# Two-layer hybrid transformer with spatial gating, memory and forget-gate attention

A Trainium2 kernel in Tile, and a series of changes to it. Each change is traced through the code, then its result is given.

The kernel carries 512 tokens of width 1024 through two layers, keeping the residual stream `h` in SBUF with features on partitions. The fp32 operands of the large products are split into an F32R `hi` and `lo` part, and `mm3` adds three TensorE products per block in PSUM; ScalarE and VectorE evacuate, GpSimd helps with sums and masks, and most weights arrive by DMA through `prepared`. Layer 0 mixes by a gated spatial unit and memory attention, layer 1 by causal attention with forget gates and memory attention; `attend` interleaves the logits of one head with the transposes and value products of the previous one. Tags with a fixed number of buffers recycle the tiles: a tile takes a slot at its first write and returns it after its last reader, and the semaphores between engines are derived from those reads and writes.

## The inputs

The reference program's inputs, by name, type and shape:

~~~text
x: float32 [1, 512, 1024]
mem: float32 [1, 256, 1024]
ln_mix_pre: float32 [2, 1024]
ln_mix_post: float32 [2, 1024]
ln_ffn_pre: float32 [2, 1024]
ln_ffn_post: float32 [2, 1024]
ln_mem: float32 [2, 1024]
w_mem_kv: float32 [2, 1024, 512]
w_out: float32 [2, 1024, 1024]
w_ffn_gate: float32 [2, 1024, 2816]
w_ffn_up: float32 [2, 1024, 2816]
w_ffn_down: float32 [2, 2816, 1024]
w_in_a: float32 [1, 1024, 1792]
w_spatial: float32 [1, 6, 128, 128]
b_spatial: float32 [1, 6, 128]
ln_v_g: float32 [1, 768]
ln_v_b: float32 [1, 768]
ln_shared: float32 [1024]
w_shared_kv: float32 [1024, 1548]
b_forget: float32 [12]
w_in_b: float32 [1, 1024, 1024]
~~~

## The kernel

This version passes the check below.

~~~python
from contextlib import ExitStack
import concourse.bass as bass
import concourse.tile as tile
from concourse import mybir
from concourse._compat import with_exitstack
F32 = mybir.dt.float32
F32R = mybir.dt.float32r
AF = mybir.ActivationFunctionType
ALU = mybir.AluOpType
AX = mybir.AxisListType
PSUM = bass.MemoryType.PSUM
P = 128
T = 512
D = 1024
KT = 8
TB = T // P
NMEM = 256
MAIN = 768
NG = 6
HID = 22
HEADS = 12
MH = 4
RMS_EPS = 1e-6
LN_EPS = 1e-5
NEG = -1.0e30
G_MIX_PRE, G_MIX_POST, G_FFN_PRE, G_FFN_POST, G_MEM, G_SHARED = 0, 2, 4, 6, 8, 10
HALVES = ((0, 256), (256, 512))
FULL = (0, 512)
ORDER = (6, 7, 0, 1, 2, 3, 4, 5)
@with_exitstack
def hybrid(ctx: ExitStack, tc: tile.TileContext, i: dict, out: bass.AP):
    nc = tc.nc
    cp = ctx.enter_context(tc.tile_pool(name="const", bufs=1))
    ap = ctx.enter_context(tc.tile_pool(name="acts", bufs=32))
    yp = ctx.enter_context(tc.tile_pool(name="plain", bufs=12))
    tp = ctx.enter_context(tc.tile_pool(name="temps", bufs=4))
    wp = ctx.enter_context(tc.tile_pool(name="weights", bufs=4))
    sp = ctx.enter_context(tc.tile_pool(name="small", bufs=8))
    pp = ctx.enter_context(tc.tile_pool(name="psum", bufs=3, space=PSUM))
    n_of = {}
    last_load = [None]
    def name(s):
        n_of[s] = n_of.get(s, 0) + 1
        return f"{s}_{n_of[s]}"
    def act(s, dt=F32R, shape=(P, T)):
        return ap.tile(list(shape), dt, tag="a", name=name(s))
    def plain(s, shape=(P, T), dt=F32):
        return yp.tile(list(shape), dt, tag="y", name=name(s))
    def prob(s, shape=(P, T)):
        return tp.tile(list(shape), F32, tag="p", name=name(s), bufs=6)
    def temp(s, shape=(P, T), tag="t", bufs=4, dt=F32):
        return tp.tile(list(shape), dt, tag=tag, name=name(s), bufs=bufs)
    def small(s, n=4, dt=F32):
        return sp.tile([P, n], dt, tag=f"s{n}", name=name(s))
    def ps(tag, shape=(P, T), s="ps"):
        return pp.tile(list(shape), F32, tag=tag, name=name(s), bufs=2 if tag == "tr" else 3)
    V, A, PE, G = nc.vector, nc.scalar, nc.tensor, nc.gpsimd
    gains = cp.tile([P, 11 * 8 + 8], F32, name="gains")
    nc.scalar.dma_start(gains, i["gains"])
    def gain(block, k):
        c = block * KT + k
        return gains[:, c : c + 1]
    ident = cp.tile([P, P], F32, name="ident")
    tmp = temp("ones")
    V.memset(tmp, 1.0)
    G.affine_select(out=ident, in_=tmp[:, :P], pattern=[[1, P]], compare_op=ALU.is_equal,
                    fill=0.0, base=0, channel_multiplier=-1)
    tri = cp.tile([P, T], F32R, name="tri")
    G.affine_select(out=tri, in_=tmp, pattern=[[1, T]], compare_op=ALU.is_ge,
                    fill=0.0, base=0, channel_multiplier=-1)
    ident_r = cp.tile([P, P], F32R, name="ident_r")
    V.tensor_copy(ident_r, ident)
    neg_f = temp("neg_f")
    V.memset(neg_f, 0.0)
    G.affine_select(out=neg_f[:, :P], in_=neg_f[:, :P], pattern=[[-1, P]], compare_op=ALU.is_ge,
                    fill=NEG, base=0, channel_multiplier=1)
    neg = cp.tile([P, P], F32R, name="neg")
    V.tensor_copy(neg, neg_f[:, :P])
    avg = cp.tile([P, 1], F32, name="avg")
    V.memset(avg, 1.0 / D)
    mhalf = cp.tile([P, 4], F32, name="mhalf")
    V.memset(mhalf, -0.5)
    def prepared(src, shape, eng=None):
        kt, w = shape
        n = kt * w
        raw = wp.tile([P, 1024], F32, tag="raw", name=name("raw"), bufs=2)
        dst = raw[:, :n].rearrange("p (a b) -> p a b", a=src.shape[1]) if len(src.shape) == 3 else raw[:, :n]
        last_load[0] = nc.sync.dma_start(dst, src)
        return weight_parts(raw, shape, eng)
    def weight_parts(raw, shape, eng=None):
        kt, w = shape
        n = kt * w
        hi = wp.tile([P, 1024], F32R, tag="hi", name=name("whi"))
        lo = wp.tile([P, 1024], F32R, tag="lo", name=name("wlo"))
        A.copy(hi[:, :n], raw[:, :n])
        (eng or V).tensor_sub(lo[:, :n], raw[:, :n], hi[:, :n])
        return [(hi[:, d : d + w], lo[:, d : d + w]) for d in range(0, n, w)]
    def mm3(o, w, x, start, stop):
        PE.matmul(o, w[0], x[0], start=start, stop=False)
        PE.matmul(o, w[0], x[1], start=False, stop=False)
        PE.matmul(o, w[1], x[0], start=False, stop=stop)
    def group(ws, xs, cols, tags, nk=KT, order=None, what="ps"):
        c0, c1 = cols
        outs = [ps(t, (P, c1 - c0), s=what) for t in tags]
        order = order or range(nk)
        for n, k in enumerate(order):
            for w, o in zip(ws, outs):
                mm3(o, w[k], (xs[k][0][:, c0:c1], xs[k][1][:, c0:c1]), n == 0, n == nk - 1)
        return outs
    def later(src_dst):
        with tc.issue_after(last_load[0].ins):
            for dst, src in src_dst:
                nc.sync.dma_start(dst, src)
    def split(src, hi, lo):
        A.copy(hi, src)
        V.tensor_sub(lo, src, hi)
    def scaled_parts(src, g, hi, lo):
        A.activation(hi, src, AF.Copy, scale=g)
        V.scalar_tensor_tensor(out=lo, in0=src, scalar=g, in1=hi, op0=ALU.mult, op1=ALU.subtract)
    def mean_cols(acc, tbs, st):
        for tb in tbs:
            PE.matmul(st[:, tb : tb + 1], acc[:, tb * P : (tb + 1) * P], avg, start=True, stop=True)
    def broadcast(r4, tbs, o, c0):
        for tb in tbs:
            PE.matmul(o[:, tb * P - c0 : (tb + 1) * P - c0], r4[:, tb : tb + 1].to_broadcast([P, P]),
                      ident, start=True, stop=True)
    def rsqrt(dst, src, n):
        G.tensor_tensor(out=dst, in0=src, in1=mhalf[:, :n], op=ALU.pow)
    class Norm:
        def __init__(self, s, width=T):
            self.acc = tp.tile([P, width], F32, tag="acc", name=name(f"acc_{s}"), bufs=2)
            self.r4 = small("r4")
            self.seen = {}
        def add(self, src, cols, eng=None):
            c0, c1 = cols
            if cols not in self.seen:
                self.seen[cols] = True
                A.activation(self.acc[:, c0:c1], src, AF.Square)
            else:
                sq = temp("sq", (P, 256), "sq", 3)
                A.activation(sq[:, : c1 - c0], src, AF.Square)
                (eng or G).tensor_add(self.acc[:, c0:c1], self.acc[:, c0:c1], sq[:, : c1 - c0])
        def finish(self, cols, extra=None):
            c0, c1 = cols
            tbs = range(c0 // P, c1 // P)
            t0, t1 = c0 // P, c1 // P
            st = ps("tr", (P, 4), s="st")
            mean_cols(self.acc, tbs, st)
            v = small("var")
            if extra is not None:
                e2 = small("e2")
                V.tensor_mul(e2[:, t0:t1], extra[:, t0:t1], extra[:, t0:t1])
                V.tensor_mul(v[:, t0:t1], st[:, t0:t1], e2[:, t0:t1])
                V.tensor_scalar_add(v[:, t0:t1], v[:, t0:t1], RMS_EPS)
            else:
                V.tensor_scalar_add(v[:, t0:t1], st[:, t0:t1], RMS_EPS)
            rsqrt(self.r4[:, t0:t1], v[:, t0:t1], t1 - t0)
            if extra is not None:
                V.tensor_mul(self.r4[:, t0:t1], self.r4[:, t0:t1], extra[:, t0:t1])
        def spread(self, cols, dst=None):
            c0, c1 = cols
            rb = ps("tr", (P, c1 - c0), s="rb")
            broadcast(self.r4, range(c0 // P, c1 // P), rb, c0)
            if dst is None:
                return rb
            V.tensor_copy(dst[:, c0:c1], rb)
    h = cp.tile([P, KT, T], F32, name="h")
    rbc = cp.tile([P, T], F32, name="rbc")
    def normed_parts(block, k, cols, hi, lo):
        c0, c1 = cols
        scaled_parts(h[:, k, c0:c1], gain(block, k), hi[:, c0:c1], lo[:, c0:c1])
    def parts(s):
        return [(act(f"{s}hi"), act(f"{s}lo")) for _ in range(KT)]
    mem_kv = []
    rmem = cp.tile([P, NMEM], F32, name="rmem")
    r4m = cp.tile([P, 2], F32, name="r4m")
    def load_mem():
        tiles = [plain("mem", (P, 2, NMEM)) for _ in range(KT // 2)]
        later([(t, i["mem"][:, 2 * k2 : 2 * k2 + 2, :]) for k2, t in enumerate(tiles)])
        return [tiles[k // 2][:, k % 2, :] for k in range(KT)]
    def mem_stats(memt):
        nm = Norm("mem", NMEM)
        for k in range(KT):
            nm.add(memt[k], (0, NMEM))
        nm.finish((0, NMEM))
        nm.spread((0, NMEM), rmem)
        V.tensor_copy(r4m, nm.r4[:, :2])
    def mem_project(layer, memt):
        xs = []
        for k in range(KT):
            t = act("mparts", shape=(P, 2, NMEM))
            scaled_parts(memt[k], gain(G_MEM + layer, k), t[:, 0, :], t[:, 1, :])
            xs.append((t[:, 0, :], t[:, 1, :]))
        keys = []
        for m in range(2):
            w = prepared(i["w_mem_k"][layer, m], (KT, P))
            [o] = group([w], xs, (0, NMEM), ["mm"])
            kf = temp("memk", (P, NMEM))
            V.tensor_mul(kf, o, rmem)
            hi = cp.tile([P, NMEM], F32R, tag=f"memk_hi{m}", name=f"memk_hi{layer}{m}")
            lo = cp.tile([P, NMEM], F32R, tag=f"memk_lo{m}", name=f"memk_lo{layer}{m}")
            split(kf, hi, lo)
            keys.append((hi, lo))
        vals = []
        ws = [prepared(i["w_mem_v"][layer, kh], (4, 256)) for kh in range(2)]
        for mt in range(2):
            o = ps("mm", (P, 256), s="memv")
            for k in range(KT):
                w = ws[k // 4][k % 4]
                mm3(o, (xs[k][0][:, mt * P : (mt + 1) * P], xs[k][1][:, mt * P : (mt + 1) * P]),
                    w, k == 0, k == KT - 1)
            vf = temp("memv", (P, 256))
            V.tensor_scalar_mul(vf, o, r4m[:, mt : mt + 1])
            hi = cp.tile([P, 2, 192], F32R, tag=f"memv_hi{mt}", name=f"memv_hi{layer}{mt}")
            lo = cp.tile([P, 2, 192], F32R, tag=f"memv_lo{mt}", name=f"memv_lo{layer}{mt}")
            value_parts(vf.rearrange("p (a b) -> p a b", a=2), hi, lo)
            vals.append((hi, lo))
        return keys, vals
    def value_parts(src, hi, lo):
        G.memset(hi[:, :, 64:128].bitcast(F32), 0.0)
        G.memset(lo[:, :, 64:128].bitcast(F32), 0.0)
        for j in range(2):
            s = src[:, :, j * 64 : (j + 1) * 64]
            a, b = hi[:, :, j * 128 : j * 128 + 64], lo[:, :, j * 128 : j * 128 + 64]
            A.copy(a, s)
            V.tensor_sub(b, s, a)
    def store(src, mixed, m):
        mixed[m] = act("mixedhi"), act("mixedlo")
        split(src, *mixed[m])
    class Softmax:
        def __init__(self):
            self.nmx, self.sm = small("nmx"), small("sm")
            self.p, self.tr = {}, {}
        def weigh(self, tb, lg, p):
            c = slice(tb, tb + 1)
            V.reduce_max(out=self.nmx[:, c], in_=lg, axis=AX.X, negate=True)
            A.activation(p, lg, AF.Exp, bias=self.nmx[:, c], accum_out=self.sm[:, c])
            self.p[tb] = p
        def norm(self, tb):
            c, p = slice(tb, tb + 1), self.p[tb]
            V.reciprocal(self.sm[:, c], self.sm[:, c])
            V.tensor_scalar_mul(p, p, self.sm[:, c])
        def turn(self, n, pieces):
            tr = ps("tr", s="tr")
            hi, lo = temp("pT", dt=F32R), temp("pT", dt=F32R)
            for at, src in enumerate(pieces):
                PE.transpose(tr[:, at * P : (at + 1) * P], src, ident)
            w = len(pieces) * P
            split(tr[:, :w], hi[:, :w], lo[:, :w])
            self.tr[n] = hi, lo
    class MemHead(Softmax):
        def __init__(self, layer, pr, j, q, shared, dst):
            super().__init__()
            self.kv, self.pr, self.j, self.q, self.shared, self.dst = mem_kv[layer], pr, j, q[pr], shared, dst
            self.blocks = (0, 1)
        def logits(self, tb):
            if tb % 2:
                self.two = prob("mp", (P, 2, NMEM))
            lg = ps("lg", (P, NMEM), s="mlg")
            r, c = slice(64 * self.j, 64 * self.j + 64), slice(tb * P, (tb + 1) * P)
            q, k = self.q, self.kv[0][self.pr]
            mm3(lg, (q[0][r, c], q[1][r, c]), (k[0][r, :], k[1][r, :]), True, True)
            self.weigh(tb, lg, self.two[:, tb % 2, :])
        def transpose(self, b):
            self.turn(b, [self.p[tb][:, b * P : (b + 1) * P] for tb in range(TB)])
        def values(self, b):
            if self.j == 0 and b == 0:
                self.shared.append(ps("lg", s="mo"))
            v = self.kv[1][b]
            c = slice(64 * self.j, 64 * self.j + 128)
            mm3(self.shared[0], (v[0][:, self.pr, c], v[1][:, self.pr, c]), self.tr[b],
                (self.j, b) == (0, 0), (self.j, b) == (1, 1))
            if (self.j, b) == (1, 1):
                store(self.shared[0], self.dst, 6 + self.pr)
    class FoxHead(Softmax):
        TURNS = ((0,), (1, 3), (2,))
        def __init__(self, pr, j, shared, pad, cL, cR, dst):
            super().__init__()
            self.pr, self.j, self.shared, self.pad, self.cL, self.cR, self.dst = pr, j, shared, pad, cL, cR, dst
            self.blocks = (0, 1, 2)
        def logits(self, tb):
            q, kk = self.shared["qk"]
            n_h = 2 * self.pr + self.j
            r = slice(64 * self.j, 64 * self.j + 64)
            p0, t3 = 32 * (n_h % 4), n_h // 4
            n = (tb + 1) * P
            c = slice(tb * P, n)
            lg = ps("mm" if tb == 0 else "lg", s="lg")
            PE.matmul(lg[:, :n], q[0][r, c], kk[0][r, :n], start=True, stop=False)
            PE.matmul(lg[:, :n], q[0][r, c], kk[1][r, :n], start=False, stop=False)
            PE.matmul(lg[:, :n], q[1][r, c], kk[0][r, :n], start=False, stop=False)
            PE.matmul(lg[:, :n], self.cL[t3][p0 : p0 + 12, c], self.cR[p0 : p0 + 12, :n], start=False,
                      stop=False, tile_position=(p0, 0))
            PE.matmul(lg[:, c], ident_r, neg, start=False, stop=True)
            if tb:
                self.room = prob("p")
            if tb == 2:
                self.beside = self.room
            at = 384 if tb == 0 else 0
            self.weigh(tb, lg[:, :n], (self.beside if tb == 0 else self.room)[:, at : at + n])
        def transpose(self, b):
            self.turn(b, [self.p[tb][:, sb * P : (sb + 1) * P] for sb in self.TURNS[b] for tb in range(sb, TB)])
        def values(self, b):
            if self.j == 0 and b == 0:
                self.shared["o"] = ps("mm", s="o")
            o, at = self.shared["o"], 0
            c = slice(64 * self.j, 64 * self.j + 128)
            for sb in self.TURNS[b]:
                n = T - sb * P
                x = tuple(t[:, at : at + n] for t in self.tr[b])
                mm3(o[:, sb * P :], (self.pad[0][:, sb, c], self.pad[1][:, sb, c]), x,
                    (self.j, sb) == (0, 0), (self.j, sb) == (1, 2))
                at += n
            if (self.j, b) == (1, 2):
                store(o, self.dst, self.pr)
    def attend(heads, before={}):
        prev = None
        for n, u in enumerate(list(heads) + [None]):
            if n in before:
                before[n]()
            r = prev
            for what in ("T0", "S3", "T1", "S2", "N3", "S1", "N2", "V0", "S0", "N1", "T2", "V1", "N0", "V2"):
                x = int(what[1])
                if what[0] in "SN":
                    if u:
                        (u.logits if what[0] == "S" else u.norm)(x)
                elif r and x in r.blocks:
                    (r.transpose if what[0] == "T" else r.values)(x)
            prev = u
    def mem_heads(layer, q, mixed):
        heads = []
        for pr in range(2):
            shared = []
            heads += [MemHead(layer, pr, j, q, shared, mixed) for j in range(2)]
        return heads
    def layer_a():
        a = parts("a")
        pre = Norm("x")
        wq = []
        for k in range(KT):
            nc.sync.dma_start(h[:, k, :], i["x"][:, k, :])
            normed_parts(G_MIX_PRE, k, FULL, *a[k])
            for c0, c1 in HALVES:
                pre.add(h[:, k, c0:c1], (c0, c1))
            if k in (1, 5):
                wq.append(prepared(i["w_a_q"][len(wq)], (KT, P)))
        for cols in HALVES:
            pre.finish(cols)
            pre.spread(cols, rbc)
        with tc.tile_pool(name="sgu", bufs=1) as lp:
            lng = lp.tile([P, MAIN], F32, name="lng")
            lnb = lp.tile([P, MAIN], F32, name="lnb")
            bsp = lp.tile([P, NG, P], F32, name="bsp")
            q = [scaled_queries(group([w], a, FULL, ["mm"])[0], rbc) for w in wq]
            memt = load_mem()
            mem_stats(memt)
            mem_kv.append(mem_project(0, memt))
            mixed = [None] * KT
            attend(mem_heads(0, q, mixed))
            vg = {}
            for j in range(3):
                ws = [prepared(i["w_a_v"][j, kh], (4, 256)) for kh in range(2)]
                for tp2 in range(2):
                    o = ps("mm", (P, 2, 256), s="v")
                    vt = plain("vg", (P, 2, 256))
                    for n in range(2):
                        c = slice((2 * tp2 + n) * P, (2 * tp2 + n + 1) * P)
                        for k in range(KT):
                            w = ws[k // 4][k % 4]
                            mm3(o[:, n, :], (a[k][0][:, c], a[k][1][:, c]), w, k == 0, k == KT - 1)
                        tk = 2 * tp2 + n
                        A.activation(vt[:, n, :], o[:, n, :], AF.Gelu_apprx_tanh,
                                     scale=pre.r4[:, tk : tk + 1])
                    vg[j, tp2] = vt
            later([(lng, i["ln_v_g"].partition_broadcast(P)), (lnb, i["ln_v_b"].partition_broadcast(P)),
                   (bsp.rearrange("p a b -> p (a b)"), i["b_sp"].partition_broadcast(P))])
            us = []
            for m in range(NG):
                w = prepared(i["w_a_u"][m], (KT, P))
                [o] = group([w], a, FULL, ["mm"])
                us.append(plain("u"))
                V.tensor_mul(us[m], o, rbc)
                A.activation(us[m], us[m], AF.Gelu_apprx_tanh)
            wsf = wp.tile([P, 1024], F32, tag="raw", name="wsf", bufs=2)
            later([(wsf[:, :MAIN].rearrange("p (a b) -> p a b", a=NG), i["w_sp"])])
            G.affine_select(out=wsf[:, :MAIN].rearrange("p (a b) -> p a b", a=NG),
                            in_=wsf[:, :MAIN].rearrange("p (a b) -> p a b", a=NG), pattern=[[0, NG], [1, P]],
                            compare_op=ALU.is_ge, fill=0.0, base=0, channel_multiplier=-1)
            ws = weight_parts(wsf, (NG, P))
            mv = lp.tile([P, TB, 2], F32, name="mv")
            for tk in range(TB):
                st = sp.tile([P, 3, 6], F32, tag="bn", name=name("bn"))
                for j in range(3):
                    V.bn_stats(out=st[:, j, :], in_=vg[j, tk // 2][:, tk % 2, :])
                V.bn_aggr(out=mv[:, tk, :], in_=st)
            rv = small("rv")
            V.tensor_scalar_add(rv, mv[:, :, 1], LN_EPS)
            rsqrt(rv, rv, 4)
            vp = {}
            for j in range(3):
                c = slice(j * 256, (j + 1) * 256)
                for tp2 in range(2):
                    vt = vg[j, tp2]
                    for n in range(2):
                        tk = 2 * tp2 + n
                        V.tensor_scalar(out=vt[:, n, :], in0=vt[:, n, :], scalar1=mv[:, tk, 0:1],
                                        scalar2=rv[:, tk : tk + 1], op0=ALU.subtract, op1=ALU.mult)
                    V.tensor_mul(vt, vt, lng[:, c].unsqueeze(1).to_broadcast([P, 2, 256]))
                    V.tensor_add(vt, vt, lnb[:, c].unsqueeze(1).to_broadcast([P, 2, 256]))
                    hi, lo = act("vhi", shape=(P, 2, 256)), act("vlo", shape=(P, 2, 256))
                    split(vt, hi, lo)
                    vp[j, tp2] = (hi, lo)
            for g in range(NG):
                o = ps("mm", (P, TB, P), s="s")
                for tk in range(TB):
                    hi, lo = vp[g // 2, tk // 2]
                    c = slice((g % 2) * P, (g % 2 + 1) * P)
                    mm3(o[:, tk, :], (hi[:, tk % 2, c], lo[:, tk % 2, c]), ws[g],
                        True, True)
                t = temp("s", (P, TB, P))
                V.tensor_add(t, o, bsp[:, g, :].unsqueeze(1).to_broadcast([P, TB, P]))
                t2 = temp("sgu")
                V.tensor_mul(t2, t.rearrange("p a b -> p (a b)"), us[g])
                store(t2, mixed, g)
        return mixed
    def scaled_queries(o, r):
        f = temp("q")
        V.scalar_tensor_tensor(out=f, in0=o, scalar=0.125, in1=r, op0=ALU.mult, op1=ALU.mult)
        hi, lo = act("qhi"), act("qlo")
        split(f, hi, lo)
        return hi, lo
    def residual(ys, norm, cols, post, pre, xs, extra=None, last=False):
        c0, c1 = cols
        norm.finish(cols, extra)
        rb = norm.spread(cols)
        for k in range(KT):
            t = temp("upd", (P, 256), "upd", 3)
            V.scalar_tensor_tensor(out=t[:, : c1 - c0], in0=ys[k][:, c0:c1], scalar=gain(post, k), in1=rb,
                                   op0=ALU.mult, op1=ALU.mult)
            V.tensor_add(h[:, k, c0:c1], h[:, k, c0:c1], t[:, : c1 - c0])
            if last:
                nc.sync.dma_start(out[:, k, c0:c1], h[:, k, c0:c1])
            else:
                normed_parts(pre, k, cols, *xs[k])
    def next_norm(norm, cols, dst):
        c0, c1 = cols
        for k in range(KT):
            norm.add(h[:, k, c0:c1], cols)
        norm.finish(cols)
        norm.spread(cols, dst)
    def halves(xs, weights, nk, order, evac):
        ws = [weights(m) for m in range(4, KT)]
        for cols in HALVES:
            for m, w in enumerate(ws, 4):
                [o] = group([w], xs, cols, ["mm" if m % 2 else "lg"], nk, order)
                evac(m, o, cols)
    def mix_out(layer, mixed):
        norm = Norm(f"mix{layer}")
        ys = [plain("y") for _ in range(KT)]
        def evac(m, o, cols):
            c0, c1 = cols
            V.tensor_copy(ys[m][:, c0:c1], o)
            norm.add(o, cols, V)
        def weights(m):
            return prepared(i["w_out"][layer, m], (KT, P))
        for m in range(4):
            [o] = group([weights(m)], mixed, FULL, ["mm" if m % 2 else "lg"], order=ORDER)
            V.tensor_copy(ys[m], o)
            for c0, c1 in HALVES:
                norm.add(ys[m][:, c0:c1], (c0, c1))
        halves(mixed, weights, KT, ORDER, evac)
        return norm, ys
    def boundary(norm, ys, post, extra, pre, nnorm, dst, lead):
        xs = parts("xs")
        run = lead(xs)
        for cols in HALVES:
            residual(ys, norm, cols, post, pre, xs, extra)
            c0, c1 = cols
            for k in range(KT):
                nnorm.add(h[:, k, c0:c1], cols)
            nnorm.finish(cols)
            nnorm.spread(cols, dst)
            run(cols)
        return xs
    def feed_forward(layer, mix_norm, mix_ys, extra=None):
        nnorm = Norm(f"pre{layer}")
        norm = Norm(f"ffn{layer}")
        rb = rbc
        groups = ((0, 8), (8, 16), (16, 22))
        def hidden(gate, up, f, cols):
            c0, c1 = cols
            n = c1 - c0
            gr = temp("gr")
            V.tensor_mul(gr[:, :n], gate, rb[:, c0:c1])
            s = temp("silu")
            A.activation(s[:, :n], gr[:, :n], AF.Silu)
            ff = temp("f")
            V.tensor_mul(ff[:, :n], up, s[:, :n])
            split(ff[:, :n], f[0][:, c0:c1], f[1][:, c0:c1])
        def blocks(m, eng=None):
            return [prepared(i[n][layer, m], (KT, P), eng) for n in ("w_gate", "w_up")]
        fs = []
        def lead(xs):
            fs.extend((act("fhi"), act("flo")) for _ in range(2))
            ws = blocks(0) + blocks(1, G)
            def run(cols):
                outs = group(ws, xs, cols, ["mm", "lg"] * 2)
                for m in range(2):
                    hidden(outs[2 * m], outs[2 * m + 1], fs[m], cols)
            return run
        a = boundary(mix_norm, mix_ys, G_MIX_POST + layer, None, G_FFN_PRE + layer, nnorm, rb, lead)
        ys = [plain("y") for _ in range(KT)]
        for gi, (k0, k1) in enumerate(groups):
            for m in range(k0 + len(fs), k1):
                fs.append((act("fhi"), act("flo")))
                outs = [group([w], a, FULL, [t])[0] for w, t in zip(blocks(m), ("mm", "lg"))]
                hidden(*outs, fs[-1], FULL)
            nk = k1 - k0
            final = gi == len(groups) - 1
            if final and extra:
                extra()
            def down(m):
                return prepared(i["w_down"][layer, m][:, k0:k1, :], (nk, P))
            def evac(m, o, cols):
                y = ys[m][:, cols[0] : cols[1]]
                if gi == 0:
                    A.copy(y, o)
                else:
                    V.tensor_add(y, o, y)
            for m in range(4 if final else KT):
                [o] = group([down(m)], fs, FULL, ["mm" if m % 2 else "lg"], nk)
                evac(m, o, FULL)
                if final:
                    for c0, c1 in HALVES:
                        norm.add(ys[m][:, c0:c1], (c0, c1))
            def last_evac(m, o, cols):
                evac(m, o, cols)
                norm.add(ys[m][:, cols[0] : cols[1]], cols, V)
            if final:
                halves(fs, down, nk, None, last_evac)
            fs = []
        return norm, ys, nnorm.r4
    def layer_b(norm, ys, extra, fp):
        bnorm = Norm("b")
        r4b = bnorm.r4
        qm = [(act("qhi"), act("qlo")) for _ in range(2)]
        qs = [plain("q") for _ in range(6)]
        def queries(m, o, cols):
            c0, c1 = cols
            f = qs[m] if m < 6 else temp("q")
            V.scalar_tensor_tensor(out=f[:, c0:c1], in0=o, scalar=0.125, in1=rbc[:, c0:c1],
                                   op0=ALU.mult, op1=ALU.mult)
            if m >= 6:
                split(f[:, c0:c1], qm[m - 6][0][:, c0:c1], qm[m - 6][1][:, c0:c1])
        def lead(xs):
            first = (6, 7, 0, 1)
            ws = [prepared(i["w_b_q"][m], (KT, P), G if m < 6 else None) for m in first]
            def run(cols):
                for m, o in zip(first, group(ws, xs, cols, ["mm", "lg"] * 2)):
                    queries(m, o, cols)
            return run
        a = boundary(norm, ys, G_FFN_POST, extra, G_MIX_PRE + 1, bnorm, rbc, lead)
        for m in range(2, 6):
            [o] = group([prepared(i["w_b_q"][m], (KT, P))], a, FULL, ["mm" if m % 2 else "lg"])
            queries(m, o, FULL)
        mixed = [None] * KT
        padded = [[fp.tile([P, TB, 192], F32R, name=f"pad{n}{x}") for x in range(2)] for n in range(2)]
        for t in padded[0] + padded[1]:
            G.memset(t[:, :, 64:128].bitcast(F32), 0.0)
        s_act = parts("s")
        for k in range(KT):
            normed_parts(G_SHARED, k, FULL, *s_act[k])
        attend(mem_heads(1, qm, mixed))
        wf = wp.tile([P, KT, HEADS], F32, tag="wf", name="wf", bufs=1)
        wfh = wp.tile([P, KT, HEADS], F32R, tag="wfh", name="wfh", bufs=1)
        wfl = wp.tile([P, KT, HEADS], F32R, tag="wfl", name="wfl", bufs=1)
        later([(wf, i["w_f"])])
        split(wf, wfh, wfl)
        o = ps("mm", s="f")
        for k in range(KT):
            mm3(o[:HEADS, :], (wfh[:, k, :], wfl[:, k, :]), s_act[k], k == 0, k == KT - 1)
        zr = plain("zr")
        V.tensor_copy(zr[:HEADS, :], o[:HEADS, :])
        zt = ps("tr", (P, TB, HEADS), s="zt")
        for tb in range(TB):
            PE.transpose(zt[:, tb, :], zr[:HEADS, tb * P : (tb + 1) * P], ident[:HEADS, :HEADS])
        bf = cp.tile([P, HEADS], F32, name="bf")
        later([(bf, i["b_f"].partition_broadcast(P))])
        def fsmall(s, dt=F32):
            return sp.tile([P, TB, HEADS], dt, tag="fs", name=name(s), bufs=10)
        z = fsmall("z")
        for tb in range(TB):
            V.scalar_tensor_tensor(out=z[:, tb, :], in0=zt[:, tb, :], scalar=r4b[:, tb : tb + 1], in1=bf,
                                   op0=ALU.mult, op1=ALU.add)
        az, e, w1, l1, c1_ = fsmall("az"), fsmall("e"), fsmall("w1"), fsmall("l1"), fsmall("c1")
        A.activation(az, z, AF.Abs)
        A.activation(e, az, AF.Exp, scale=-1.0)
        V.tensor_scalar_add(w1, e, 1.0)
        A.activation(l1, w1, AF.Ln)
        V.scalar_tensor_tensor(out=c1_, in0=w1, scalar=-1.0, in1=e, op0=ALU.add, op1=ALU.subtract)
        V.reciprocal(w1, w1)
        V.tensor_mul(c1_, c1_, w1)
        V.tensor_sub(l1, l1, c1_)
        lf = fsmall("lf")
        V.scalar_tensor_tensor(out=lf, in0=z, scalar=0.0, in1=l1, op0=ALU.min, op1=ALU.subtract)
        lfh, lfl = fsmall("lfh", F32R), fsmall("lfl", F32R)
        split(lf, lfh, lfl)
        cs = ps("mm", s="cs")
        for tb in range(TB):
            n = T - tb * P
            for part in (lfh, lfl):
                PE.matmul(cs[:HEADS, tb * P :], part[:, tb, :], tri[:, :n],
                          start=(tb == 0 and part is lfh), stop=(tb == TB - 1 and part is lfl))
        ch, cl, nh, nl = (plain(s, dt=F32R) for s in ("ch", "cl", "nh", "nl"))
        A.copy(ch[:HEADS, :], cs[:HEADS, :])
        V.tensor_sub(cl[:HEADS, :], cs[:HEADS, :], ch[:HEADS, :])
        A.activation(nh[:HEADS, :], cs[:HEADS, :], AF.Copy, scale=-1.0)
        V.scalar_tensor_tensor(out=nl[:HEADS, :], in0=cs[:HEADS, :], scalar=-1.0, in1=nh[:HEADS, :],
                               op0=ALU.mult, op1=ALU.subtract)
        cL, cR, one = [act("cL") for _ in range(3)], act("cR"), act("one")
        V.memset(cR.bitcast(F32), 1.0)
        V.memset(one.bitcast(F32), 1.0)
        for t3 in range(3):
            G.memset(cL[t3].bitcast(F32), 0.0)
            own = slice(4 * t3, 4 * t3 + 4)
            for row, src in enumerate((one, one, ch, cl)):
                nc.sync.dma_start(cL[t3][4 * t3 + row :: 32, :].bitcast(F32), src[own, :].bitcast(F32))
            for row, src in enumerate((nh, nl)):
                nc.sync.dma_start(cR[4 * t3 + row :: 32, :].bitcast(F32), src[own, :].bitcast(F32))
        keys, vals = [], {}
        for m in range(6):
            keys.append(act("k", F32))
            [o] = group([prepared(i["w_k"][m], (KT, P))], s_act, FULL, ["mm"])
            V.tensor_mul(keys[m], o, rbc)
        for j in range(3):
            ws = [prepared(i["w_v"][j, kh], (4, 256)) for kh in range(2)]
            for t2 in range(2):
                vf = plain("vf", (P, 2, 256))
                for n in range(2):
                    tk = 2 * t2 + n
                    o = ps("mm", (P, 256), s="v")
                    c = slice(tk * P, (tk + 1) * P)
                    for k in range(KT):
                        mm3(o, (s_act[k][0][:, c], s_act[k][1][:, c]), ws[k // 4][k % 4], k == 0, k == KT - 1)
                    V.tensor_scalar_mul(vf[:, n, :], o, r4b[:, tk : tk + 1])
                vals[j, t2] = vf
        heads, before = [], {}
        for pr in range(6):
            shared, pad = {}, padded[pr % 2]
            before[max(len(heads) - 1, 0)] = lambda pr=pr, shared=shared, pad=pad: pair_parts(pr, shared, pad)
            heads += [FoxHead(pr, j, shared, pad, cL, cR, mixed) for j in range(2)]
        def pair_parts(pr, shared, pad):
            q, kk = [(act("hi"), act("lo")) for _ in range(2)]
            split(qs[pr], *q)
            split(keys[pr], *kk)
            for t2 in range(2):
                src = vals[pr // 2, t2][:, :, (pr % 2) * P : (pr % 2 + 1) * P]
                for x in range(2):
                    a, b = (t[:, 2 * t2 : 2 * t2 + 2, 128 * x : 128 * x + 64] for t in pad)
                    A.copy(a, src[:, :, 64 * x : 64 * x + 64])
                    G.tensor_sub(b, src[:, :, 64 * x : 64 * x + 64], a)
            shared["qk"] = q, kk
        attend(heads, before)
        return mixed
    mixed = layer_a()
    norm, ys = mix_out(0, mixed)
    norm, ys, extra = feed_forward(0, norm, ys, lambda: mem_kv.append(mem_project(1, load_mem())))
    with tc.tile_pool(name="fox", bufs=1) as fp:
        mixed = layer_b(norm, ys, extra, fp)
    norm, ys = mix_out(1, mixed)
    norm, ys, extra = feed_forward(1, norm, ys)
    for cols in HALVES:
        residual(ys, norm, cols, G_FFN_POST + 1, None, None, extra, last=True)
def _blocks(w):
    k, m = w.shape
    return w.reshape(k // P, P, m // P, P).transpose(2, 1, 0, 3)
def _moving(w):
    m = w.shape[1]
    return w.reshape(2, 4, P, m // 256, 256).transpose(3, 0, 2, 1, 4)
def kernel(**inputs):
    import numpy as np
    import concourse.bacc as bacc
    from concourse.bass_utils import run_bass_kernel_spmd
    x = {k: np.asarray(v) for k, v in inputs.items()}
    col = lambda v: v.reshape(KT, P).T
    tokens = lambda v: v[0].T.reshape(KT, P, -1).transpose(1, 0, 2)
    gains = [col(x[n][l]) for n in ("ln_mix_pre", "ln_mix_post", "ln_ffn_pre", "ln_ffn_post", "ln_mem")
             for l in range(2)] + [col(x["ln_shared"]), np.zeros((P, 8), np.float32)]
    in_a, skv, in_b = x["w_in_a"][0], x["w_shared_kv"], x["w_in_b"][0]
    flat = lambda w: w.reshape(*w.shape[:-2], -1)
    stack = lambda f, w: np.stack([f(w[l]) for l in range(2)])
    arrays = {
        "x": tokens(x["x"]),
        "mem": tokens(x["mem"]),
        "gains": np.concatenate(gains, axis=1),
        "w_a_u": flat(_blocks(in_a[:, :MAIN])),
        "w_a_v": flat(_moving(in_a[:, MAIN : 2 * MAIN])),
        "w_a_q": flat(_blocks(in_a[:, 2 * MAIN :])),
        "w_mem_k": stack(lambda w: flat(_blocks(w[:, :256])), x["w_mem_kv"]),
        "w_mem_v": stack(lambda w: flat(_moving(w[:, 256:])[0]), x["w_mem_kv"]),
        "w_out": stack(lambda w: flat(_blocks(w)), x["w_out"]),
        "w_gate": stack(lambda w: flat(_blocks(w)), x["w_ffn_gate"]),
        "w_up": stack(lambda w: flat(_blocks(w)), x["w_ffn_up"]),
        "w_down": stack(_blocks, x["w_ffn_down"]),
        "w_k": flat(_blocks(skv[:, :MAIN])),
        "w_v": flat(_moving(skv[:, MAIN : 2 * MAIN])),
        "w_f": skv[:, 2 * MAIN :].reshape(KT, P, HEADS).transpose(1, 0, 2),
        "w_b_q": flat(_blocks(in_b)),
        "w_sp": x["w_spatial"][0].transpose(2, 0, 1),
        "b_sp": x["b_spatial"][0].reshape(-1),
        "ln_v_g": x["ln_v_g"][0],
        "ln_v_b": x["ln_v_b"][0],
        "b_f": x["b_forget"],
    }
    arrays = {f"in_{n}": np.ascontiguousarray(a) for n, a in arrays.items()}
    nc = bacc.Bacc("TRN2", target_bir_lowering=False, num_devices=1)
    aps = {n[3:]: nc.dram_tensor(n, a.shape, mybir.dt.from_np(a.dtype), kind="ExternalInput").ap()
           for n, a in arrays.items()}
    out = nc.dram_tensor("out", (P, KT, T), F32, kind="ExternalOutput").ap()
    with tile.TileContext(nc) as tc:
        hybrid(tc, aps, out)
    r = run_bass_kernel_spmd(nc, [arrays], core_ids=[0])
    got = r.results[0]["out"]
    return np.ascontiguousarray(got.transpose(1, 0, 2).reshape(D, T).T[None])
~~~

## The check

Each version is built for the chip and then run in the instruction-level simulator with its race detector on. The run must end, and the outputs must be finite and agree with the reference within bounds. A version can fail by a data race (a PSUM bank conflict among them), a semaphore race, a deadlock, NaN or inf, wrong values, a read of memory that it has not written, or a refusal by the build. The simulator fills memory that was never written with NaN and refuses most reads of bytes that still belong to an earlier tile. Tile gives a tile its slot at its first write; tiles of one tag take their slots in the order in which the code first writes them, while other ready work may be reordered; a deadlock over slots is found when the kernel is built.

## Change 1, to the kernel above

~~~diff
--- before.py
+++ after.py
@@ -31,7 +31,7 @@
 def hybrid(ctx: ExitStack, tc: tile.TileContext, i: dict, out: bass.AP):
     nc = tc.nc
     cp = ctx.enter_context(tc.tile_pool(name="const", bufs=1))
-    ap = ctx.enter_context(tc.tile_pool(name="acts", bufs=32))
+    ap = ctx.enter_context(tc.tile_pool(name="acts", bufs=37))
     yp = ctx.enter_context(tc.tile_pool(name="plain", bufs=12))
     tp = ctx.enter_context(tc.tile_pool(name="temps", bufs=4))
     wp = ctx.enter_context(tc.tile_pool(name="weights", bufs=4))
@@ -197,10 +197,9 @@
             [o] = group([w], xs, (0, NMEM), ["mm"])
             kf = temp("memk", (P, NMEM))
             V.tensor_mul(kf, o, rmem)
-            hi = cp.tile([P, NMEM], F32R, tag=f"memk_hi{m}", name=f"memk_hi{layer}{m}")
-            lo = cp.tile([P, NMEM], F32R, tag=f"memk_lo{m}", name=f"memk_lo{layer}{m}")
-            split(kf, hi, lo)
-            keys.append((hi, lo))
+            both = act("memk", shape=(P, 2, NMEM))
+            keys.append((both[:, 0, :], both[:, 1, :]))
+            split(kf, *keys[m])
         vals = []
         ws = [prepared(i["w_mem_v"][layer, kh], (4, 256)) for kh in range(2)]
         for mt in range(2):
@@ -211,8 +210,7 @@
                     w, k == 0, k == KT - 1)
             vf = temp("memv", (P, 256))
             V.tensor_scalar_mul(vf, o, r4m[:, mt : mt + 1])
-            hi = cp.tile([P, 2, 192], F32R, tag=f"memv_hi{mt}", name=f"memv_hi{layer}{mt}")
-            lo = cp.tile([P, 2, 192], F32R, tag=f"memv_lo{mt}", name=f"memv_lo{layer}{mt}")
+            hi, lo = act("memv", shape=(P, 2, 192)), act("memv", shape=(P, 2, 192))
             value_parts(vf.rearrange("p (a b) -> p a b", a=2), hi, lo)
             vals.append((hi, lo))
         return keys, vals
@@ -285,7 +283,7 @@
             p0, t3 = 32 * (n_h % 4), n_h // 4
             n = (tb + 1) * P
             c = slice(tb * P, n)
-            lg = ps("mm" if tb == 0 else "lg", s="lg")
+            lg = ps("lg", s="lg")
             PE.matmul(lg[:, :n], q[0][r, c], kk[0][r, :n], start=True, stop=False)
             PE.matmul(lg[:, :n], q[0][r, c], kk[1][r, :n], start=False, stop=False)
             PE.matmul(lg[:, :n], q[1][r, c], kk[0][r, :n], start=False, stop=False)
@@ -313,20 +311,25 @@
                 at += n
             if (self.j, b) == (1, 2):
                 store(o, self.dst, self.pr)
-    def attend(heads, before={}):
-        prev = None
+    def attend(heads, before={}, between={}):
+        r = None
         for n, u in enumerate(list(heads) + [None]):
             if n in before:
                 before[n]()
-            r = prev
-            for what in ("T0", "S3", "T1", "S2", "N3", "S1", "N2", "V0", "S0", "N1", "T2", "V1", "N0", "V2"):
+            more = list(between.get(n, ()))
+            for what in ("T0", "S3", "T1", "S2", "N3", "F0", "S1", "N2", "V0", "S0", "N1", "T2", "V1", "N0", "F1", "V2"):
                 x = int(what[1])
-                if what[0] in "SN":
+                if what[0] == "F":
+                    if more:
+                        more.pop(0)()
+                elif what[0] in "SN":
                     if u:
                         (u.logits if what[0] == "S" else u.norm)(x)
                 elif r and x in r.blocks:
                     (r.transpose if what[0] == "T" else r.values)(x)
-            prev = u
+            for f in more:
+                f()
+            r = u
     def mem_heads(layer, q, mixed):
         heads = []
         for pr in range(2):
@@ -570,7 +573,21 @@
         s_act = parts("s")
         for k in range(KT):
             normed_parts(G_SHARED, k, FULL, *s_act[k])
-        attend(mem_heads(1, qm, mixed))
+        keys, vals, wv = [], {}, {}
+        def key_block(m):
+            keys.append(act("k", F32))
+            [o] = group([prepared(i["w_k"][m], (KT, P))], s_act, FULL, ["mm"])
+            V.tensor_mul(keys[m], o, rbc)
+        def value_block(j, tk):
+            if tk == 0:
+                wv[j] = [prepared(i["w_v"][j, kh], (4, 256)) for kh in range(2)]
+            if tk % 2 == 0:
+                vals[j, tk // 2] = plain("vf", (P, 2, 256))
+            o = ps("mm", (P, 256), s="v")
+            c = slice(tk * P, (tk + 1) * P)
+            for k in range(KT):
+                mm3(o, (s_act[k][0][:, c], s_act[k][1][:, c]), wv[j][k // 4][k % 4], k == 0, k == KT - 1)
+            V.tensor_scalar_mul(vals[j, tk // 2][:, tk % 2, :], o, r4b[:, tk : tk + 1])
         wf = wp.tile([P, KT, HEADS], F32, tag="wf", name="wf", bufs=1)
         wfh = wp.tile([P, KT, HEADS], F32R, tag="wfh", name="wfh", bufs=1)
         wfl = wp.tile([P, KT, HEADS], F32R, tag="wfl", name="wfl", bufs=1)
@@ -627,23 +644,9 @@
                 nc.sync.dma_start(cL[t3][4 * t3 + row :: 32, :].bitcast(F32), src[own, :].bitcast(F32))
             for row, src in enumerate((nh, nl)):
                 nc.sync.dma_start(cR[4 * t3 + row :: 32, :].bitcast(F32), src[own, :].bitcast(F32))
-        keys, vals = [], {}
-        for m in range(6):
-            keys.append(act("k", F32))
-            [o] = group([prepared(i["w_k"][m], (KT, P))], s_act, FULL, ["mm"])
-            V.tensor_mul(keys[m], o, rbc)
-        for j in range(3):
-            ws = [prepared(i["w_v"][j, kh], (4, 256)) for kh in range(2)]
-            for t2 in range(2):
-                vf = plain("vf", (P, 2, 256))
-                for n in range(2):
-                    tk = 2 * t2 + n
-                    o = ps("mm", (P, 256), s="v")
-                    c = slice(tk * P, (tk + 1) * P)
-                    for k in range(KT):
-                        mm3(o, (s_act[k][0][:, c], s_act[k][1][:, c]), ws[k // 4][k % 4], k == 0, k == KT - 1)
-                    V.tensor_scalar_mul(vf[:, n, :], o, r4b[:, tk : tk + 1])
-                vals[j, t2] = vf
+        pieces = [lambda j=j, tk=tk: value_block(j, tk) for j in range(3) for tk in range(TB)]
+        attend(mem_heads(1, qm, mixed), between={n: [pieces.pop(0) for _ in range(2 + (n < 2))] for n in range(5)})
+        key_block(0)
         heads, before = [], {}
         for pr in range(6):
             shared, pad = {}, padded[pr % 2]
@@ -660,7 +663,7 @@
                     A.copy(a, src[:, :, 64 * x : 64 * x + 64])
                     G.tensor_sub(b, src[:, :, 64 * x : 64 * x + 64], a)
             shared["qk"] = q, kk
-        attend(heads, before)
+        attend(heads, before, {n: [lambda m=m: key_block(m) for m in ms] for n, ms in enumerate(((1, 2), (3, 4), (5,)))})
         return mixed
     mixed = layer_a()
     norm, ys = mix_out(0, mixed)
~~~

The change widens the `acts` pool to 37, moves the memory keys and values into it, puts every `FoxHead` logit tile in `lg`, and interleaves `key_block` and `value_block` with attention. Two things are to be checked: whether the 37 slots cover `s_act`, `keys`, `q`, `kk`, `cL`, `cR` and `mixed` when live together, and whether `keys` and `vals` are written before each `pair_parts` reads them.

`act` always draws on tag `a`. As memory attention starts in `layer_b`, `s_act` holds 16 slots, `qm` 4, the layer-1 `memk` and `memv` tiles 6, and `cL`, `cR` and `one` 5: 31. Two stored `mixed` pairs make at most 35. Afterwards `s_act`, `cL`, `cR` and those pairs remain, 24. In the second `attend`, two sets of `q` and `kk` add 8 and `keys[1]` to `keys[5]` add at most 5, because `keys[0]` is read by `pair_parts(0)` alone. That is at most 37, and `key_block(5)` is the last reader of `s_act`, so 16 slots return next. The pool covers the set. Its five added slots cost 10 KiB per partition, and the `memk` and `memv` tiles that leave `cp` free 4×1 + 4×1.5 = 10 KiB.

`before` calls `pair_parts` at n = 0, 1, 3, 5, 7 and 9. `key_block(0)` precedes the loop, blocks 1 and 2 belong to n=0, 3 and 4 to n=1, 5 to n=2, so each `keys[pr]` is written at an earlier step. Memory attention takes 3+3+2+2+2 = 12 value pieces, with `for f in more:` running what `F0` and `F1` leave. All `vals` are therefore written before `pair_parts(0)`, and the tracked dependencies order the reads behind them.

Verdict: it passes the check.

Result: the version passed the check.

## Change 2, on top of change 1

~~~diff
--- before.py
+++ after.py
@@ -628,13 +628,14 @@
             for part in (lfh, lfl):
                 PE.matmul(cs[:HEADS, tb * P :], part[:, tb, :], tri[:, :n],
                           start=(tb == 0 and part is lfh), stop=(tb == TB - 1 and part is lfl))
-        ch, cl, nh, nl = (plain(s, dt=F32R) for s in ("ch", "cl", "nh", "nl"))
-        A.copy(ch[:HEADS, :], cs[:HEADS, :])
-        V.tensor_sub(cl[:HEADS, :], cs[:HEADS, :], ch[:HEADS, :])
-        A.activation(nh[:HEADS, :], cs[:HEADS, :], AF.Copy, scale=-1.0)
-        V.scalar_tensor_tensor(out=nl[:HEADS, :], in0=cs[:HEADS, :], scalar=-1.0, in1=nh[:HEADS, :],
-                               op0=ALU.mult, op1=ALU.subtract)
-        cL, cR, one = [act("cL") for _ in range(3)], act("cR"), act("one")
+        cc = plain("cc", dt=F32R)
+        ch, cl, nh, nl = (cc[32 * n : 32 * n + HEADS, :] for n in range(4))
+        A.copy(ch, cs[:HEADS, :])
+        V.tensor_sub(cl, cs[:HEADS, :], ch)
+        A.activation(nh, ch, AF.Copy, scale=-1.0)
+        V.tensor_sub(nl, ch, cs[:HEADS, :])
+        cL, one = [act("cL") for _ in range(3)], act("one")
+        cR = tp.tile([P, T], F32R, tag="acc", name="cR", bufs=2)
         V.memset(cR.bitcast(F32), 1.0)
         V.memset(one.bitcast(F32), 1.0)
         for t3 in range(3):
~~~

The change packs `ch`, `cl`, `nh` and `nl` into one tile `cc` at 32-partition offsets, derives `nh` and `nl` from `ch`, and takes `cR` from the `acc` tag. Two things are to be checked: whether `nh` plus `nl` still equals the negated `cs`, and whether the two `acc` slots let `cR` stay intact until the last `FoxHead.logits` without blocking a `Norm`.

`ch` is `cs` rounded to F32R, and `cl` is `cs` minus `ch`. `nh` copies `ch` with `scale=-1.0`; negating a value already in F32R rounds nothing, so `nh` is exactly the negative of `ch`. `V.tensor_sub(nl, ch, cs[:HEADS, :])` is the mirrored subtraction, so `nl` is the negative of `cl`, and the sum is the negated `cs` as closely as `ch` and `cl` carry it. The views start at partitions 0, 32, 64 and 96 with twelve rows each, and `own` stays inside those rows. Nothing overlaps or is read unwritten.

`acc` has two slots. Before `cR` they belong to `ffn0` and `b`, whose last readers are the `mean_cols` matmuls of `finish` inside `boundary`, ahead of `V.memset(cR.bitcast(F32), 1.0)`. `cR` then keeps its slot until its last reader in `FoxHead.logits`. `mix1` takes the other slot. `pre1` is the third owner and is first written after `mix_out(1, mixed)`, whose groups need every `mixed` pair and hence every logit. No `Norm` stands in a circle with `cR`.

Verdict: it passes the check.

Result: the version passed the check.

## Change 3, to the kernel above

~~~diff
--- before.py
+++ after.py
@@ -64,9 +64,6 @@
     tmp = temp("ones")
     V.memset(tmp, 1.0)
     G.affine_select(out=ident, in_=tmp[:, :P], pattern=[[1, P]], compare_op=ALU.is_equal,
-                    fill=0.0, base=0, channel_multiplier=-1)
-    tri = cp.tile([P, T], F32R, name="tri")
-    G.affine_select(out=tri, in_=tmp, pattern=[[1, T]], compare_op=ALU.is_ge,
                     fill=0.0, base=0, channel_multiplier=-1)
     ident_r = cp.tile([P, P], F32R, name="ident_r")
     V.tensor_copy(ident_r, ident)
@@ -224,9 +221,6 @@
             a, b = hi[:, :, j * 128 : j * 128 + 64], lo[:, :, j * 128 : j * 128 + 64]
             A.copy(a, s)
             V.tensor_sub(b, s, a)
-    def store(src, mixed, m):
-        mixed[m] = act("mixedhi"), act("mixedlo")
-        split(src, *mixed[m])
     class Softmax:
         def __init__(self):
             self.nmx, self.sm = small("nmx"), small("sm")
@@ -265,13 +259,13 @@
             self.turn(b, [self.p[tb][:, b * P : (b + 1) * P] for tb in range(TB)])
         def values(self, b):
             if self.j == 0 and b == 0:
-                self.shared.append(ps("lg", s="mo"))
+                self.shared.append(ps("mm", s="mo"))
             v = self.kv[1][b]
             c = slice(64 * self.j, 64 * self.j + 128)
             mm3(self.shared[0], (v[0][:, self.pr, c], v[1][:, self.pr, c]), self.tr[b],
                 (self.j, b) == (0, 0), (self.j, b) == (1, 1))
             if (self.j, b) == (1, 1):
-                store(self.shared[0], self.dst, 6 + self.pr)
+                split(self.shared[0], *self.dst)
     class FoxHead(Softmax):
         TURNS = ((0,), (1, 3), (2,))
         def __init__(self, pr, j, shared, pad, cL, cR, dst):
@@ -312,7 +306,7 @@
                     (self.j, sb) == (0, 0), (self.j, sb) == (1, 2))
                 at += n
             if (self.j, b) == (1, 2):
-                store(o, self.dst, self.pr)
+                split(o, *self.dst)
     def attend(heads, before={}):
         prev = None
         for n, u in enumerate(list(heads) + [None]):
@@ -331,7 +325,7 @@
         heads = []
         for pr in range(2):
             shared = []
-            heads += [MemHead(layer, pr, j, q, shared, mixed) for j in range(2)]
+            heads += [MemHead(layer, pr, j, q, shared, mixed[6 + pr]) for j in range(2)]
         return heads
     def layer_a():
         a = parts("a")
@@ -355,7 +349,7 @@
             memt = load_mem()
             mem_stats(memt)
             mem_kv.append(mem_project(0, memt))
-            mixed = [None] * KT
+            mixed = parts("mixed")
             attend(mem_heads(0, q, mixed))
             vg = {}
             for j in range(3):
@@ -421,7 +415,7 @@
                 V.tensor_add(t, o, bsp[:, g, :].unsqueeze(1).to_broadcast([P, TB, P]))
                 t2 = temp("sgu")
                 V.tensor_mul(t2, t.rearrange("p a b -> p (a b)"), us[g])
-                store(t2, mixed, g)
+                split(t2, *mixed[g])
         return mixed
     def scaled_queries(o, r):
         f = temp("q")
@@ -563,14 +557,20 @@
         for m in range(2, 6):
             [o] = group([prepared(i["w_b_q"][m], (KT, P))], a, FULL, ["mm" if m % 2 else "lg"])
             queries(m, o, FULL)
-        mixed = [None] * KT
+        mixed = parts("mixed")
+        attend(mem_heads(1, qm, mixed))
+        tri_f = temp("tri_f")
+        V.memset(tri_f, 1.0)
+        G.affine_select(out=tri_f, in_=tri_f, pattern=[[1, T]], compare_op=ALU.is_ge,
+                        fill=0.0, base=0, channel_multiplier=-1)
+        tri = plain("tri", dt=F32R)
+        V.tensor_copy(tri, tri_f)
         padded = [[fp.tile([P, TB, 192], F32R, name=f"pad{n}{x}") for x in range(2)] for n in range(2)]
         for t in padded[0] + padded[1]:
             G.memset(t[:, :, 64:128].bitcast(F32), 0.0)
         s_act = parts("s")
         for k in range(KT):
             normed_parts(G_SHARED, k, FULL, *s_act[k])
-        attend(mem_heads(1, qm, mixed))
         wf = wp.tile([P, KT, HEADS], F32, tag="wf", name="wf", bufs=1)
         wfh = wp.tile([P, KT, HEADS], F32R, tag="wfh", name="wfh", bufs=1)
         wfl = wp.tile([P, KT, HEADS], F32R, tag="wfl", name="wfl", bufs=1)
@@ -579,7 +579,7 @@
         o = ps("mm", s="f")
         for k in range(KT):
             mm3(o[:HEADS, :], (wfh[:, k, :], wfl[:, k, :]), s_act[k], k == 0, k == KT - 1)
-        zr = plain("zr")
+        zr = temp("zr")
         V.tensor_copy(zr[:HEADS, :], o[:HEADS, :])
         zt = ps("tr", (P, TB, HEADS), s="zt")
         for tb in range(TB):
@@ -611,7 +611,7 @@
             for part in (lfh, lfl):
                 PE.matmul(cs[:HEADS, tb * P :], part[:, tb, :], tri[:, :n],
                           start=(tb == 0 and part is lfh), stop=(tb == TB - 1 and part is lfl))
-        ch, cl, nh, nl = (plain(s, dt=F32R) for s in ("ch", "cl", "nh", "nl"))
+        ch, cl, nh, nl = (temp(s, dt=F32R) for s in ("ch", "cl", "nh", "nl"))
         A.copy(ch[:HEADS, :], cs[:HEADS, :])
         V.tensor_sub(cl[:HEADS, :], cs[:HEADS, :], ch[:HEADS, :])
         A.activation(nh[:HEADS, :], cs[:HEADS, :], AF.Copy, scale=-1.0)
@@ -630,7 +630,7 @@
         keys, vals = [], {}
         for m in range(6):
             keys.append(act("k", F32))
-            [o] = group([prepared(i["w_k"][m], (KT, P))], s_act, FULL, ["mm"])
+            [o] = group([prepared(i["w_k"][m], (KT, P))], s_act, FULL, ["mm" if m % 2 else "lg"])
             V.tensor_mul(keys[m], o, rbc)
         for j in range(3):
             ws = [prepared(i["w_v"][j, kh], (4, 256)) for kh in range(2)]
@@ -638,7 +638,7 @@
                 vf = plain("vf", (P, 2, 256))
                 for n in range(2):
                     tk = 2 * t2 + n
-                    o = ps("mm", (P, 256), s="v")
+                    o = ps("mm" if n else "lg", (P, 256), s="v")
                     c = slice(tk * P, (tk + 1) * P)
                     for k in range(KT):
                         mm3(o, (s_act[k][0][:, c], s_act[k][1][:, c]), ws[k // 4][k % 4], k == 0, k == KT - 1)
@@ -648,7 +648,7 @@
         for pr in range(6):
             shared, pad = {}, padded[pr % 2]
             before[max(len(heads) - 1, 0)] = lambda pr=pr, shared=shared, pad=pad: pair_parts(pr, shared, pad)
-            heads += [FoxHead(pr, j, shared, pad, cL, cR, mixed) for j in range(2)]
+            heads += [FoxHead(pr, j, shared, pad, cL, cR, mixed[pr]) for j in range(2)]
         def pair_parts(pr, shared, pad):
             q, kk = [(act("hi"), act("lo")) for _ in range(2)]
             split(qs[pr], *q)
~~~

The change builds `tri` inside `layer_b`, creates `mixed` up front through `parts`, runs the second memory attention before `s_act`, and moves several tiles between tags. Two things are to be checked: whether the four `t` slots hold `ch`, `cl`, `nh` and `nl` until their DMAs have read them, and whether `mixed` tiles get `acts` slots only at their `split` writes, leaving room for `s_act`.

Tag `t` has four slots. In `layer_b`, after the memory attention, its writers run in the order `tri_f`, `zr`, `ch`, `cl`, `nh`, `nl`. `zr` feeds `zt`, then `z`, the gate and `cs`, and `tri_f` feeds `tri`, which `cs` also reads; both are finished when `A.copy(ch[:HEADS, :], cs[:HEADS, :])` runs. The four tiles fill the tag. Each has three DMA readers, one per `t3`, and a slot returns only after them. The next users are the `pT` tiles of the second `attend`; the DMAs need nothing from those, so the wait ends.

`parts("mixed")` only creates 16 tile objects; a slot is taken at the first write, which in `layer_b` is `split(self.shared[0], *self.dst)` or `split(o, *self.dst)`. After memory attention pairs 6 and 7 hold 4 of 32 slots, and `xs` has had its last reader in the `w_b_q` groups. `s_act` brings 20, `cR`, `one` and `cL` 25. With `one` copied out, six `keys` make 30. `s_act` is last read by the `w_v` matmuls, which take no `acts` slot, so `pair_parts(0)` finds room.

Verdict: it passes the check.

Result: the version passed the check.

## Change 4, on top of change 3

~~~diff
--- before.py
+++ after.py
@@ -236,7 +236,7 @@
             V.tensor_scalar_mul(p, p, self.sm[:, c])
         def turn(self, n, pieces):
             tr = ps("tr", s="tr")
-            hi, lo = temp("pT", dt=F32R), temp("pT", dt=F32R)
+            hi, lo = act("pT"), act("pT")
             for at, src in enumerate(pieces):
                 PE.transpose(tr[:, at * P : (at + 1) * P], src, ident)
             w = len(pieces) * P
@@ -249,7 +249,7 @@
             self.blocks = (0, 1)
         def logits(self, tb):
             if tb % 2:
-                self.two = prob("mp", (P, 2, NMEM))
+                self.two = act("mp", F32, (P, 2, NMEM))
             lg = ps("lg", (P, NMEM), s="mlg")
             r, c = slice(64 * self.j, 64 * self.j + 64), slice(tb * P, (tb + 1) * P)
             q, k = self.q, self.kv[0][self.pr]
~~~

The change takes the `pT` pairs in `turn` and the `mp` tiles in `MemHead.logits` from the `acts` pool instead of the temporaries. Two things are to be checked: whether 32 slots suffice in `layer_a` while `a`, `q`, `mp`, `pT` and `mixed` are live, and whether they suffice in the `FoxHead` phase beside `keys`, `q`, `kk`, `cL`, `cR` and `mixed`.

In `layer_a`, `a` holds 16 slots and `q` 4; the 8 `mparts` tiles are last read in `mem_project`, before attention. A `MemHead` writes one `mp` at `S3` and one at `S1`. While the next head writes its two, the previous head may still have its two, so at most 4 are live. `T0` and `T1` write one `pT` pair each, 4 tiles, which `V0` and `V1` read in the same step. Even with both `mixed` pairs counted the sum is 16+4+4+4+4 = 32, so 32 slots suffice.

In the `FoxHead` phase `s_act` is finished, since the `w_v` matmuls precede `attend`. `V0` reads the first `pT` pair before `T2` writes the third, so 4 `pT` tiles are live. At n=2·pr+1, after `pair_parts(pr+1)`, `cL` and `cR` hold 4, two sets of `q` and `kk` 8, the unread `keys` 4−pr, and `mixed` 4+2·pr. With `pT` that is 24+pr, at most 28 at pr=4; the key being split adds one. The count stays below 32, so no first write waits on a later reader.

Verdict: it passes the check.

Result: the version passed the check.

## Change 5, on top of change 2

~~~diff
--- before.py
+++ after.py
@@ -210,7 +210,8 @@
                     w, k == 0, k == KT - 1)
             vf = temp("memv", (P, 256))
             V.tensor_scalar_mul(vf, o, r4m[:, mt : mt + 1])
-            hi, lo = act("memv", shape=(P, 2, 192)), act("memv", shape=(P, 2, 192))
+            hi = cp.tile([P, 2, 192], F32R, tag=f"memv_hi{mt}", name=f"memv_hi{layer}{mt}")
+            lo = cp.tile([P, 2, 192], F32R, tag=f"memv_lo{mt}", name=f"memv_lo{layer}{mt}")
             value_parts(vf.rearrange("p (a b) -> p a b", a=2), hi, lo)
             vals.append((hi, lo))
         return keys, vals
~~~

The change moves the memory value tiles `hi` and `lo` from the `acts` pool back to per-`mt` tags in `cp`, leaving `acts` at 37 buffers. Two things are to be checked: whether layer 1's writes to the single-slot `memv_hi` and `memv_lo` tags follow layer 0's last `MemHead.values` reads, and whether all pools open together, `fox` included, fit in an SBUF partition.

Each `memv_hi` and `memv_lo` tag has one slot. Layer 0's tiles are last read by `MemHead.values` inside `layer_a`. Layer 1's are first written by `mem_project(1, load_mem())`, which `extra()` calls in `feed_forward(0, ...)`. Those reads need nothing from layer 1, so the reuse is ordered and ends.

The pools opened through `ctx` stay open throughout, and a tag reserves all its buffers. Per partition, `acts` takes 37×2 = 74 KiB, `plain` 24, and `temps` 12+8+4+3+3 = 30. `weights` takes 8+16+16 and 1.1 for the `wf` tiles, and `small` over 2.5. `const` has 22.9 for `h`, `rbc`, `tri`, `rmem`, `gains` and the 128-column masks, and now four tiles of 2×192×4 bytes, 6 KiB. That exceeds 200 KiB. The SBUF — State Buffer page of the Trainium skill gives about 208 KiB usable, which leaves under 8. `sgu` needs 3 KiB each for `lng`, `lnb` and `bsp` plus `mv`, over 9 KiB, and cannot be placed. `fox`, with four `pad` tiles of 3 KiB, would not fit either, but `sgu` opens first.

Verdict: the build refuses it.

Result: the version was refused by the build.

~~~text
ValueError: Not enough space for pool "sgu" with 9.03125 kb per partition, max_allocated=0 in MemoryType.SB. There was 6.8125 kb per partition left
  Pool allocated at kernel.py:354
  line 726, in kernel: hybrid(tc, aps, out)
~~~

## Change 6, on top of change 1

~~~diff
--- before.py
+++ after.py
@@ -31,7 +31,7 @@
 def hybrid(ctx: ExitStack, tc: tile.TileContext, i: dict, out: bass.AP):
     nc = tc.nc
     cp = ctx.enter_context(tc.tile_pool(name="const", bufs=1))
-    ap = ctx.enter_context(tc.tile_pool(name="acts", bufs=37))
+    ap = ctx.enter_context(tc.tile_pool(name="acts", bufs=32))
     yp = ctx.enter_context(tc.tile_pool(name="plain", bufs=12))
     tp = ctx.enter_context(tc.tile_pool(name="temps", bufs=4))
     wp = ctx.enter_context(tc.tile_pool(name="weights", bufs=4))
@@ -197,9 +197,10 @@
             [o] = group([w], xs, (0, NMEM), ["mm"])
             kf = temp("memk", (P, NMEM))
             V.tensor_mul(kf, o, rmem)
-            both = act("memk", shape=(P, 2, NMEM))
-            keys.append((both[:, 0, :], both[:, 1, :]))
-            split(kf, *keys[m])
+            hi = cp.tile([P, NMEM], F32R, tag=f"memk_hi{m}", name=f"memk_hi{layer}{m}")
+            lo = cp.tile([P, NMEM], F32R, tag=f"memk_lo{m}", name=f"memk_lo{layer}{m}")
+            split(kf, hi, lo)
+            keys.append((hi, lo))
         vals = []
         ws = [prepared(i["w_mem_v"][layer, kh], (4, 256)) for kh in range(2)]
         for mt in range(2):
@@ -210,7 +211,8 @@
                     w, k == 0, k == KT - 1)
             vf = temp("memv", (P, 256))
             V.tensor_scalar_mul(vf, o, r4m[:, mt : mt + 1])
-            hi, lo = act("memv", shape=(P, 2, 192)), act("memv", shape=(P, 2, 192))
+            hi = cp.tile([P, 2, 192], F32R, tag=f"memv_hi{mt}", name=f"memv_hi{layer}{mt}")
+            lo = cp.tile([P, 2, 192], F32R, tag=f"memv_lo{mt}", name=f"memv_lo{layer}{mt}")
             value_parts(vf.rearrange("p (a b) -> p a b", a=2), hi, lo)
             vals.append((hi, lo))
         return keys, vals
@@ -644,9 +646,10 @@
                 nc.sync.dma_start(cL[t3][4 * t3 + row :: 32, :].bitcast(F32), src[own, :].bitcast(F32))
             for row, src in enumerate((nh, nl)):
                 nc.sync.dma_start(cR[4 * t3 + row :: 32, :].bitcast(F32), src[own, :].bitcast(F32))
-        pieces = [lambda j=j, tk=tk: value_block(j, tk) for j in range(3) for tk in range(TB)]
-        attend(mem_heads(1, qm, mixed), between={n: [pieces.pop(0) for _ in range(2 + (n < 2))] for n in range(5)})
         key_block(0)
+        attend(mem_heads(1, qm, mixed), between={n: [lambda m=n + 1: key_block(m)] for n in range(5)})
+        for tk in range(TB):
+            value_block(0, tk)
         heads, before = [], {}
         for pr in range(6):
             shared, pad = {}, padded[pr % 2]
@@ -663,7 +666,8 @@
                     A.copy(a, src[:, :, 64 * x : 64 * x + 64])
                     G.tensor_sub(b, src[:, :, 64 * x : 64 * x + 64], a)
             shared["qk"] = q, kk
-        attend(heads, before, {n: [lambda m=m: key_block(m) for m in ms] for n, ms in enumerate(((1, 2), (3, 4), (5,)))})
+        pieces = [(j, tk) for j in (1, 2) for tk in range(TB)]
+        attend(heads, before, {n: [lambda x=x: value_block(*x) for x in pieces[2 * n : 2 * n + 2]] for n in range(4)})
         return mixed
     mixed = layer_a()
     norm, ys = mix_out(0, mixed)
~~~

The change returns `acts` to 32 buffers and the memory keys and values to `cp`, runs the remaining `key_block` calls during memory attention, and spreads later `value_block` calls over `FoxHead` attention. Two things are to be checked: whether `vals` is written before each `pair_parts` reads it, and whether `pair_parts(0)` can get its `act` slots while `s_act`, all `keys`, `cL`, `cR` and `mixed` hold theirs.

`pair_parts(0)` and `pair_parts(1)` read `vals[0, t2]`, written by the four `value_block(0, tk)` calls before `attend`. Later pairs read `vals[1, t2]` from n=3, traced in n=0 and n=1, and `vals[2, t2]` from n=7, traced in n=2 and n=3. That order holds.

At `pair_parts(0)`, `s_act` holds 16 slots, `keys` 6, `cL` 3, `cR` 1 and two `mixed` pairs 4: 30. `split(qs[pr], *q)` takes the last two, so `A.copy(hi, src)` for `kk` needs a 33rd slot. None can come free. `keys[0]` is read by this very split, and the other keys by later `pair_parts` calls whose tiles queue behind `kk`. `q`, `cL` and `cR` wait for `FoxHead.logits`, which read `kk`; `mixed` waits for `mix_out`.

`s_act` is last read by `value_block(2, 3)`. In n=1, `V0` writes `shared["o"]` under tag `mm` ahead of `value_block(1, 3)`, and a tag's first writes keep code order. That output needs logits, hence `kk`. So `kk` waits for `s_act`, `s_act` for the later value blocks, those for `o`, and `o` for `kk`: a deadlock.

Verdict: it deadlocks.

Result: the version deadlocked.

~~~text
DeadlockException: Deadlock detected!
Tile hi_2_6171 (needed by I-6175, InstTensorCopy from kernel.py::115) is waiting for a slot of tag 'a' of pool 'acts' (bufs=32); all of that tag's slots are held by cL_1_5551, cL_2_5552, cL_3_5553, cR_1_5554, hi_1_6169, k_1_5579, k_2_5635, k_3_5720, k_4_5812, k_5_5907, k_6_5984, lo_1_6170, mixedhi_10_6023, mixedhi_9_5868, mixedlo_10_6024, mixedlo_9_5869, shi_1_5438, shi_2_5440, shi_3_5442, shi_4_5444, shi_5_5446, shi_6_5448, shi_7_5450, shi_8_5452, slo_1_5439, slo_2_5441, slo_3_5443, slo_4_5445, slo_5_5447, slo_6_5449, slo_7_5451, slo_8_5453.
Tile raw_121_7574 (needed by I-7575, InstDMACopy from kernel.py::88) is waiting for a slot of tag 'raw' of pool 'weights' (bufs=2); all of that tag's slots are held by raw_119_7502, raw_120_7536.
[cut]
~~~

## Change 7, on top of change 2

~~~diff
--- before.py
+++ after.py
@@ -31,7 +31,7 @@
 def hybrid(ctx: ExitStack, tc: tile.TileContext, i: dict, out: bass.AP):
     nc = tc.nc
     cp = ctx.enter_context(tc.tile_pool(name="const", bufs=1))
-    ap = ctx.enter_context(tc.tile_pool(name="acts", bufs=37))
+    ap = ctx.enter_context(tc.tile_pool(name="acts", bufs=32))
     yp = ctx.enter_context(tc.tile_pool(name="plain", bufs=12))
     tp = ctx.enter_context(tc.tile_pool(name="temps", bufs=4))
     wp = ctx.enter_context(tc.tile_pool(name="weights", bufs=4))
~~~

The change lowers the `acts` pool from 37 to 32 buffers and alters nothing else. Two things are to be checked: whether `mem_project` in `layer_a` can place `memk` and `memv` beside `a`, `q` and the `mparts` tiles, and whether `pair_parts(1)` can obtain its slots while `s_act` is still held for `key_block(5)`.

In `mem_project(0, memt)`, `a` holds 16 slots, `q` 4, `mparts` 8, `memk` 2 and the first `memv` pair 2: 32 exactly. The second `memv` pair needs two more. The remaining readers of `mparts` are the `mt` = 1 matmuls, which write a `mm` bank and take weights already prepared, so they need no `acts` slot. They finish, 8 slots return, and the pair is placed.

In the memory attention of `layer_b`, `s_act` 16, `qm` 4, `memk` and `memv` 6, and `cL` and `one` 4 make 30. Each `mixed` pair is stored after the logits of its own two heads, which free two `qm` tiles and one `memk` tile, so it fits.

At `pair_parts(1)`, `s_act` holds 16, `cL` 3, `mixed` 4, pair 0's `q` and `kk` 4, and `keys[1]` and `keys[2]` 2: 29, with `cR` in `acc`. Two tiles of `q` and the `hi` of `kk` make 32, so `lo` must wait. Pair 0's tiles are last read by the logits of head n=1. These take `lg` banks, the small `nmx` and `sm` tiles, and `p` tiles, whose six slots hold three for each of two heads, and nothing from pair 1. As ready work they pass the waiting `V.tensor_sub(lo, src, hi)` and return 4 slots. Then `lo` is written, `keys[1]` is freed, and `keys[3]` to `keys[5]` raise the count to 16+3+4+4+4 = 31.

Verdict: it passes the check.

Result: the version passed the check.
